# A change to a kernel

A Trainium2 kernel in Tile. Each change is traced through the code before it is run; then its result is given, and at the end why.

## The inputs

From the reference program:

~~~python
D_MODEL = 1024
BATCH = 1
SEQ = 512
DEPTH = 2
DA_HEADS = 4
DA_QK_DIM = 64
DA_V_DIM = 2 * DA_QK_DIM
DA_ROT_DIM = DA_QK_DIM // 4
ROPE_THETA = 500000.0
Q_BLOCK = 128
RET_HEADS = 4
RET_QK_DIM = 32
RET_V_DIM = 2 * RET_QK_DIM
RET_THETA = 10000.0
RET_CHUNK = 128
POOL_GROUPS = 4
POOL_DIM = 64
POOL_WINDOWS = (2, 4, 8, 16)
DA_WIDTH = DA_HEADS * DA_V_DIM
RET_WIDTH = RET_HEADS * RET_V_DIM
POOL_WIDTH = POOL_GROUPS * POOL_DIM
MIX_WIDTH = DA_WIDTH + RET_WIDTH + POOL_WIDTH
SPLIT_SIZES = (DA_HEADS * 2 * DA_QK_DIM, DA_HEADS * 2 * DA_QK_DIM, DA_WIDTH,
               RET_HEADS * RET_QK_DIM, RET_HEADS * RET_QK_DIM, RET_WIDTH, RET_WIDTH,
               POOL_WIDTH)
IN_WIDTH = 2560
D_FF = 2816
CONV_WIDTH = 3
EPS = 1e-6
HEAD_DIM = 64
N_HEADS_TOTAL = D_MODEL // HEAD_DIM
N_SB_HEADS = N_HEADS_TOTAL // 4
DIL_GROUPS = ((128, 1), (512, 4), (2048, 16))
N_DIL_GROUPS = len(DIL_GROUPS)
HEADS_PER_GROUP = (N_HEADS_TOTAL - N_SB_HEADS) // N_DIL_GROUPS
def setup_inputs(seed=0):
    out = dict(first_inputs(seed))
    for name, value in second_inputs(seed + 1).items():
        if name != "x":
            out[name + "_2"] = value
    return out
def setup_inputs(seed=0):
    import zlib
    import numpy as np
    out = dict(_drawn_inputs(seed))
    spreads = {}
    factors = {'norm_ffn1_2': 4.159, 'norm_mix_2': 3.731, 'norm_ffn2_2': 4.237}
    for name, (base, spread) in spreads.items():
        noise = np.random.default_rng([zlib.crc32(name.encode()), seed]).standard_normal(out[name].shape)
        drawn = base * np.exp(spread * noise) if base else spread * noise
        out[name] = __import__('jax').numpy.asarray(drawn.astype(out[name].dtype))
    for name, factor in factors.items():
        out[name] = (out[name] * factor).astype(out[name].dtype)
    return out
~~~

## The kernel

This version passes the check below. Parts that the changes do not touch are left out, as marked.

~~~python
import math
from contextlib import ExitStack
import ml_dtypes
import numpy as np
import concourse.bass as bass
import concourse.tile as tile
from concourse import mybir
from concourse._compat import with_exitstack
F32 = mybir.dt.float32
F32R = mybir.dt.float32r
BF = mybir.dt.bfloat16
AF = mybir.ActivationFunctionType
OP = mybir.AluOpType
AX = mybir.AxisListType.X
L = 2
D = 1024
T = 512
NT = T // 128
KD = D // 128
FF = 2816
KF = FF // 128
EPS = 1e-6
NEG = -1e30
CHUNK = 1024
MM3 = 640
STAGES = [(kind, l) for l in range(L) for kind in ("mix1", "mlp1")]
STAGES += [(kind, l) for l in range(L) for kind in ("ffn1", "mix2", "ffn2")]
N_CHUNKS = {"mix1": 20 + 8, "mlp1": 2 * KF + KF, "ffn1": 3 * KF, "ffn2": 3 * KF, "mix2": 40 + 4 + 8}
class Stream:
    def __init__(self, nc, raw_pool, split_pool, n_raw, n_split):
        self.nc, self.raw_pool, self.split_pool = nc, raw_pool, split_pool
        self.n_raw, self.n_split = n_raw, n_split
        self.specs, self.raw, self.parts = [], {}, {}
        self.loaded = self.split = self.taken = 0
        self.done = set()
        self.oldest = 0
    def load_ahead(self):
        while self.loaded < len(self.specs) and self.loaded - self.split < self.n_raw:
            t = self.raw_pool.tile([128, CHUNK], F32, name="wraw")
            self.nc.sync.dma_start(t, self.specs[self.loaded])
            self.raw[self.loaded] = t
            self.loaded += 1
    def split_ahead(self):
        while self.split < len(self.specs) and self.split - self.oldest < self.n_split:
            self.load_ahead()
            t = self.raw.pop(self.split)
            hi = self.split_pool.tile([128, CHUNK], F32R, name="whi")
            lo = self.split_pool.tile([128, CHUNK], F32R, name="wlo")
            self.nc.scalar.activation(hi, t, AF.Copy)
            self.nc.vector.tensor_sub(lo, t, hi.bitcast(F32))
            self.parts[self.split] = (hi, lo)
            self.split += 1
            self.load_ahead()
    def take(self):
        i = self.taken
        self.taken += 1
        self.split_ahead()
        return i, self.parts[i]
    def release(self, i):
        self.done.add(i)
        del self.parts[i]
        while self.oldest in self.done:
            self.done.remove(self.oldest)
            self.oldest += 1
        self.split_ahead()
class Block:
    def __init__(self, tc, ctx, a, out):
        self.tc, self.nc, self.a, self.out = tc, tc.nc, a, out
        pool = lambda name, bufs=1, **kw: ctx.enter_context(tc.tile_pool(name=name, bufs=bufs, **kw))
        self.const = pool("const")
        self.keep = pool("keep")
        self.small = pool("small", 4)
        self.gains = pool("gains", 2)
        self.sq = pool("sq", 1)
        raw, parts = pool("wraw", 3), pool("wparts", 4)
        self.psum = pool("psum", 4, space=bass.MemoryType.PSUM)
        ctx.enter_context(tc.manual_schedule())
        self.st = Stream(self.nc, raw, parts, 3, 4)
        self.bg, self.credit = [], 0.0
        self.pending, self.clock = [], 0.0
        self.dense_tag = "a"
    def tick(self, ns):
        self.clock += ns
        while self.pending and self.pending[0][0] <= self.clock:
            self.pending.pop(0)[1]()
        self.credit += ns
        while self.bg and self.credit > 0:
            try:
                self.credit -= next(self.bg[0])
            except StopIteration:
                self.bg.pop(0)
        if not self.bg:
            self.credit = min(self.credit, 0.0)
    def drain(self):
        while self.bg:
            for _ in self.bg.pop(0):
                pass
        self.credit = 0.0
    def bank(self, tag, name):
        return self.psum.tile([128, 512], F32, name=name, tag=tag)
    def flip(self):
        self.dense_tag = "b" if self.dense_tag == "a" else "a"
    def split_to(self, hi, lo, src, copy_from=None):
        self.nc.scalar.activation(hi, src, AF.Copy)
        self.nc.vector.tensor_sub(lo, src, hi.bitcast(F32))
    def rstd(self, out, ss, n):
        w = ss.shape[-1]
        self.nc.gpsimd.tensor_scalar(out, ss, 1.0 / n, EPS, op0=OP.mult, op1=OP.add)
        self.nc.gpsimd.tensor_tensor(out, out, self.mhalf[:, :w], op=OP.pow)
    def load_gain(self, src):
        g = self.gains.tile([128, D], F32, name="gain")
        self.nc.sync.dma_start(g, bass.AP(tensor=src.tensor, offset=src.offset, ap=[[0, 128], [1, D]]))
        return g
    def mm3a(self, ps, w, h, first, last):
        mm = self.nc.tensor.matmul
        mm(ps, w[0], h[0], start=first, stop=False)
        mm(ps, w[0], h[1], start=False, stop=False)
        mm(ps, w[1], h[0], start=False, stop=last)
    def mm3b(self, ps, h, w, first, last):
        mm = self.nc.tensor.matmul
        mm(ps, h[0], w[0], start=first, stop=False)
        mm(ps, h[0], w[1], start=False, stop=False)
        mm(ps, h[1], w[0], start=False, stop=last)
    def square_sum(self, acc, src, scale=1.0):
        s = self.sq.tile([128, 512], BF, name="sqs")
        self.nc.scalar.activation(s, src, AF.Square, scale=scale, accum_out=acc)
    def x_ready(self, t, n, ss):
        self.square_sum(ss[:, n:n + 1], self.X[:, t, n * 512:(n + 1) * 512])
    def new_h(self):
        self.H = (self.keep.tile([128, KD, T], F32R, name="h_hi"), self.keep.tile([128, KD, T], F32R, name="h_lo"))
    def scaled_rows(self, t, ss, gain):
        nc = self.nc
        r = self.small.tile([128, 2], F32, name="rs")
        nc.gpsimd.tensor_add(r[:, 0:1], ss[:, 0:1], ss[:, 1:2])
        self.rstd(r[:, 1:2], r[:, 0:1], D)
        parts = []
        for n in range(2):
            xn = self.small.tile([128, 512], F32, name="xn", bufs=4)
            nc.vector.scalar_tensor_tensor(xn, self.X[:, t, n * 512:(n + 1) * 512], r[:, 1:2],
                                           gain[:, n * 512:(n + 1) * 512], op0=OP.mult, op1=OP.mult)
            parts.append(xn)
        return parts
    def to_h(self, t, parts, tag):
        nc = self.nc
        for n in range(2):
            p = self.psum.tile([128, 4, 128], F32, name="ph", tag=tag)
            for j in range(4):
                nc.tensor.transpose(p[:, j, :], parts[n][:, j * 128:(j + 1) * 128], self.ident)
            hi = self.H[0][:, 4 * n:4 * n + 4, t * 128:(t + 1) * 128]
            lo = self.H[1][:, 4 * n:4 * n + 4, t * 128:(t + 1) * 128]
            self.split_to(hi, lo, p)
    def flush(self, n):
        while self.pending and n > 0:
            self.pending.pop(0)[1]()
            n -= 1
    def fm(self, evacs, halves=False):
        tag = self.dense_tag
        blocks = []
        groups = [evacs] if halves else [[e] for e in evacs]
        for group in groups:
            got = []
            for e in group:
                if not halves:
                    got.append((self.st.take(), self.bank(tag, "pa"), e))
            if halves:
                for h in range(2):
                    self.flush(2 if h == 0 else 4)
                    for j, e in enumerate(group):
                        if h == 0:
                            got.append((self.st.take(), self.bank(tag, "pa"), e))
                        (i, w), ps, _ = got[j]
                        c = slice(h * 256, (h + 1) * 256)
                        self.fm_block(ps, w, c, 256)
                        if h == 1:
                            self.st.release(i)
                            got[j][2](ps)
            else:
                for (i, w), ps, e in got:
                    self.fm_block(ps, w, slice(0, 512), 512)
                    self.st.release(i)
                    e(ps)
    def fm_block(self, ps, w, c, n):
        for k in range(KD):
            wk = [x[:, k * 128:(k + 1) * 128] for x in w]
            self.mm3a(ps[:, c], wk, [x[:, k, c] for x in self.H], k == 0, k == KD - 1)
            self.tick(MM3 * n / 512)
    def tm(self, nk, width, rows, evac, tag, tail=0):
        per = CHUNK // width
        n_chunks = nk // per
        head = max(0, n_chunks - tail)
        ps = [self.psum.tile([128, width], F32, name="pb", tag=tag) for _ in range(NT)]
        def one(w, k, t):
            j = k % per
            wk = [x[:, j * width:(j + 1) * width] for x in w]
            self.mm3b(ps[t], rows(k, t), wk, k == 0, k == nk - 1)
            self.tick(MM3 * width / 512)
        for c in range(head):
            i, w = self.st.take()
            for k in range(c * per, (c + 1) * per):
                for t in range(NT):
                    one(w, k, t)
            self.st.release(i)
        if head == n_chunks:
            for t in range(NT):
                evac(t, ps[t])
            return
        got = [self.st.take() for _ in range(head, n_chunks)]
        for t in range(NT):
            for c, (i, w) in enumerate(got):
                for k in range((head + c) * per, (head + c + 1) * per):
                    one(w, k, t)
                if t == NT - 1:
                    self.st.release(i)
            evac(t, ps[t])
    def finish(self, nk, rows, gain, scale=None, post=None, final=False):
        nc = self.nc
        first, last = self.dense_tag, ("b" if self.dense_tag == "a" else "a")
        ss = [self.small.tile([128, 2], F32, name=f"ss{t}", tag="ss", bufs=8) for t in range(NT)]
        if post is not None:
            y0 = [None] * NT
            ys = [self.small.tile([128, 4], F32, name=f"ys{t}", tag="ss", bufs=8) for t in range(NT)]
        def part0(t, ps):
            if post is None:
                x = self.X[:, t, :512]
                nc.vector.scalar_tensor_tensor(x, ps, scale, x, op0=OP.mult, op1=OP.add)
                self.x_ready(t, 0, ss[t])
            else:
                y0[t] = ps
                self.square_sum(ys[t][:, 0:1], ps)
        def part1(t, ps):
            if post is None:
                x = self.X[:, t, 512:]
                nc.vector.scalar_tensor_tensor(x, ps, scale, x, op0=OP.mult, op1=OP.add)
            else:
                self.square_sum(ys[t][:, 1:2], ps)
                nc.gpsimd.tensor_add(ys[t][:, 2:3], ys[t][:, 0:1], ys[t][:, 1:2])
                self.rstd(ys[t][:, 3:4], ys[t][:, 2:3], D)
                for n, src in ((0, y0[t]), (1, ps)):
                    x = self.X[:, t, n * 512:(n + 1) * 512]
                    z = self.phase.tile([128, 512], F32, name="z", tag=self.z_tag[0], bufs=self.z_tag[1])
                    nc.vector.scalar_tensor_tensor(z, src, ys[t][:, 3:4], post[:, n * 512:(n + 1) * 512],
                                                   op0=OP.mult, op1=OP.mult)
                    nc.vector.tensor_add(x, x, z)
                    if n == 0:
                        self.x_ready(t, 0, ss[t])
            self.x_ready(t, 1, ss[t])
            parts = self.scaled_rows(t, ss[t], gain)
            if final:
                for n in range(2):
                    nc.sync.dma_start(self.out[0, t * 128:(t + 1) * 128, n * 512:(n + 1) * 512], parts[n])
            else:
                self.pending.append((self.clock + 7000, lambda: self.to_h(t, parts, first)))
        self.tm(nk, 512, rows, part0, first, tail=2)
        if not final:
            self.new_h()
        self.tm(nk, 512, rows, part1, last, tail=4)
        self.dense_tag = last
    def begin(self, gain):
        nc = self.nc
        self.new_h()
        for t in range(NT):
            nc.sync.dma_start(self.X[:, t], self.a["x"][0, t * 128:(t + 1) * 128])
        rows = {}
        def chain(t):
            ss = self.small.tile([128, 2], F32, name="ss", tag="ss", bufs=8)
            for n in range(2):
                self.x_ready(t, n, ss)
            rows[t] = self.scaled_rows(t, ss, gain)
        def turn(t):
            self.to_h(t, rows.pop(t), "b")
            if t + 2 < NT:
                chain(t + 2)
        chain(0)
        chain(1)
        self.pending = [(math.inf, lambda t=t: turn(t)) for t in range(NT)]
    def mlp(self, conv, next_gain, final, post=None):
        nc = self.nc
        hid = (self.phase.tile([128, KF, T], F32R, name="hid_hi"), self.phase.tile([128, KF, T], F32R, name="hid_lo"))
        acts = {}
        def put(f, h):
            nc.scalar.activation(hid[0][:, f], h, AF.Copy)
            nc.vector.tensor_sub(hid[1][:, f], h, hid[0][:, f].bitcast(F32))
        def swiglu(i, ps):
            f, up = divmod(i, 2)
            if not up:
                g = self.phase.tile([128, 512], F32, name="act", bufs=3)
                nc.scalar.activation(g, ps, AF.Silu)
                acts[f] = g
            else:
                g = acts.pop(f)
                nc.vector.tensor_mul(g, g, ps)
                put(f, g)
        def conv_gelu(i, ps):
            f, val = divmod(i, 2)
            cw, cb = conv
            c = self.phase.tile([128, 512], F32, name="cv", tag="act", bufs=3)
            nc.scalar.activation(c, ps, AF.Identity, bias=cb[:, i:i + 1], scale=cw[:, 2, i:i + 1])
            for j, s in ((1, 1), (0, 2)):
                nc.vector.scalar_tensor_tensor(c[:, s:], ps[:, :T - s], cw[:, j, i:i + 1], c[:, s:],
                                               op0=OP.mult, op1=OP.add)
            if not val:
                nc.scalar.activation(c, c, AF.Gelu_apprx_tanh)
                acts[f] = c
            else:
                g = acts.pop(f)
                nc.gpsimd.tensor_mul(g, g, c)
                put(f, g)
        e = [lambda ps, i=i: (conv_gelu if conv else swiglu)(i, ps) for i in range(2 * KF)]
        self.fm(e[:4], halves=True)
        self.fm(e[4:])
        self.flip()
        rows = lambda k, t: [x[:, k, t * 128:(t + 1) * 128] for x in hid]
        self.finish(KF, rows, next_gain, scale=0.5, post=post, final=final)
    def mlp1(self, l, next_gain, final):
        nc, a = self.nc, self.a
        cw = self.phase.tile([128, 3, 2 * KF], F32, name="cw")
        cb = self.phase.tile([128, 2 * KF], F32, name="cb")
        nc.sync.dma_start(cw, a["conv_w"][l])
        nc.sync.dma_start(cb, a["conv_b"][l])
        post = self.load_gain(a["norm_mlp_post"][l])
        self.z_tag = ("act", 3)
        self.mlp((cw, cb), next_gain, final, post)
    def ffn(self, l, next_gain, final):
        self.mlp(None, next_gain, final)
    def scratch(self, name):
        return self.phase.tile([128, 512], F32, name=name, tag="scr", bufs=self.n_scr)
    def rope(self, out, ps, mask, cos, sin):
        nc = self.nc
        sh = self.scratch("sh")
        nc.vector.stream_shuffle(sh, ps, mask)
        nc.vector.tensor_mul(out, ps, cos)
        nc.gpsimd.tensor_mul(sh, sh, sin)
        nc.gpsimd.tensor_add(out, out, sh)
    ROPE16 = [i ^ 8 if i < 16 else i for i in range(32)]
    ROPE32 = [i ^ 16 for i in range(32)]
    def fm_parts(self, tag, bufs):
        return [self.phase.tile([128, T], F32R, name=f"{tag}_{s}", tag=tag, bufs=bufs) for s in ("hi", "lo")]
    def load_masks(self):
        self.bg_tag = "b" if self.dense_tag == "a" else "a"
        w = sum(n for _, n in BF_CONSTS)
        t = self.phase.tile([128, w], BF, name="masks")
        self.nc.sync.dma_start(t, self.a["c_bf"])
        at = 0
        for name, width in BF_CONSTS:
            setattr(self, name, t[:, at:at + width])
            at += width
    def mix1(self, l, next_gain, final):
        nc, a, ph = self.nc, self.a, self.phase
        self.n_scr = 10
        self.z_tag = ("scr", 10)
        lam_init = 0.8 - 0.6 * math.exp(-0.3 * l)
        load = nc.sync.dma_start
        self.load_masks()
        rope_da = ph.tile([128, 2, T], F32, name="rope_da", tag="rope")
        load(rope_da, a["c_rope16"])
        lams = ph.tile([128, 4, 64], F32, name="lams")
        for j, name in enumerate(("lambda_q1", "lambda_k1", "lambda_q2", "lambda_k2")):
            s = a[name][l]
            load(lams[:, j], bass.AP(tensor=s.tensor, offset=s.offset, ap=[[0, 128], [1, 64]]))
        cols = ph.tile([128, 8], F32, name="cols")
        load(cols, a["mix_cols"][l])
        pw = ph.tile([128, 2, 64], F32, name="pw")
        load(pw, a["pool_w"][l])
        band = ph.tile([128, 2, 4, 128], F32, name="band")
        load(band, a["c_band"])
        bprev = ph.tile([128, 4, 16], F32, name="bprev")
        load(bprev, a["c_bprev"])
        decay = ph.tile([128, 4, T], F32, name="decay")
        load(decay, a["c_decay"])
        post = self.load_gain(a["norm_mix_post"][l])
        lam = ph.tile([128, 8], F32, name="lam")
        nc.vector.tensor_mul(lams[:, 0], lams[:, 0], lams[:, 1])
        nc.vector.tensor_mul(lams[:, 2], lams[:, 2], lams[:, 3])
        nc.vector.reduce_sum(lam[:, 0:1], lams[:, 0], axis=AX)
        nc.vector.reduce_sum(lam[:, 1:2], lams[:, 2], axis=AX)
        nc.scalar.activation(lam[:, 2:4], lam[:, 0:2], AF.Exp)
        nc.vector.tensor_sub(lam[:, 4:5], lam[:, 3:4], lam[:, 2:3])
        nc.vector.tensor_scalar(lam[:, 5:6], lam[:, 4:5], -lam_init, None, op0=OP.add)
        neglam = lam[:, 5:6]
        nc.vector.tensor_scalar(cols[:, 0:1], cols[:, 0:1], 1.0 - lam_init, None, op0=OP.mult)
        fm = {}
        mix_da = [self.fm_parts("mda", 8) for _ in range(4)]
        v_da = ph.tile([128, NT, 512], F32, name="v_da", tag="v_da")
        vg = ph.tile([128, NT, 512], F32, name="vg")
        u = ph.tile([128, NT, 256], F32, name="u")
        def to_fm(name, mask, tab):
            def evac(ps):
                fm[name] = ph.tile([128, T], F32, name="fm" + name, tag="fm", bufs=10)
                self.rope(fm[name], ps, mask, tab()[:, 0], tab()[:, 1])
            return evac
        def to_tm(dst):
            def evac(t, ps):
                nc.scalar.activation(dst[:, t], ps, AF.Copy)
            return evac
        h_rows = lambda k, t: [x[:, k, t * 128:(t + 1) * 128] for x in self.H]
        da = lambda n: to_fm(n, self.ROPE16, lambda: rope_da)
        self.fm([da("q0"), da("k0"), da("q1"), da("k1")], halves=True)
        self.tm(KD, 512, h_rows, to_tm(v_da), self.dense_tag)
        fm_order = (("q2", "k2"), ("q3", "k3"))
        self.bg.append(self.diff_attention(fm, v_da, neglam, cols[:, 0:1], mix_da))
        for q, k in fm_order:
            self.fm([da(q), da(k)])
        rope_r = ph.tile([128, 2, T], F32, name="rope_r", tag="rope")
        load(rope_r, a["c_rope32"])
        ret = lambda n: to_fm(n, self.ROPE32, lambda: rope_r)
        self.fm([ret("qr"), ret("kr")])
        self.tm(KD, 512, h_rows, to_tm(vg), self.dense_tag)
        self.tm(KD, 256, h_rows, to_tm(u), self.dense_tag)
        self.drain()
        mix_rp = [self.fm_parts("fm", 10) for _ in range(4)]
        self.bg.append(self.retention(fm, vg, decay, cols[:, 2:4], mix_rp))
        self.bg.append(self.pooling(u, band, bprev, pw, cols[:, 4:6], mix_rp))
        self.drain()
        def rows(k, t):
            c = slice(t * 128, (t + 1) * 128)
            return [x[:, c] for x in (mix_da[k] if k < 4 else mix_rp[k - 4])]
        self.finish(KD, rows, next_gain, post=post, final=final)
    def diff_attention(self, fm, v, neglam, gcol, mix):
        nc = self.nc
        units = [(h, t) for h in range(4) for t in range(NT)]
        e, at, rec, o = {}, {}, {}, {}
        def scores(h, t):
            n = 128 * (t + 1)
            q, k = fm[f"q{h}"], fm[f"k{h}"]
            if t == 0:
                rec[h] = self.small.tile([128, NT, 2], F32, name="rec", bufs=3)
            st = self.small.tile([128, 8], F32, name="st")
            es = []
            for m in range(2):
                p = slice(64 * m, 64 * m + 64)
                ps = self.bank(self.bg_tag, "psc")
                d = ps[:, n - 128:n]
                nc.tensor.matmul(d, self.ident_bf, self.causal_qk, start=True, stop=False, skip_group_check=True)
                nc.tensor.matmul(ps[:, :n], q[p, n - 128:n], k[p, :n], start=False, stop=True, skip_group_check=True)
                nc.vector.reduce_max(st[:, m:m + 1], ps[:, :n], axis=AX, negate=True)
                es.append((ps, self.scratch("e")))
            nc.vector.tensor_scalar(st[:, 2:4], st[:, 0:2], 0.125, None, op0=OP.mult)
            for m in range(2):
                ps, x = es[m]
                nc.scalar.activation(x[:, :n], ps[:, :n], AF.Exp, bias=st[:, 2 + m:3 + m], scale=0.125,
                                     accum_out=st[:, 4 + m:5 + m])
            r = rec[h][:, t]
            nc.vector.reciprocal(r, st[:, 4:6])
            nc.vector.scalar_tensor_tensor(st[:, 6:7], r[:, 1:2], st[:, 4:5], neglam, op0=OP.mult, op1=OP.mult)
            x0, x1 = es[0][1], es[1][1]
            nc.vector.scalar_tensor_tensor(x0[:, :n], x1[:, :n], st[:, 6:7], x0[:, :n], op0=OP.mult, op1=OP.add)
            e[h, t] = x0
        def turn(h, t):
            n = 128 * (t + 1)
            x = e.pop((h, t))
            ps = self.bank(self.bg_tag, "pat")
            for b in range(t + 1):
                nc.tensor.transpose(ps[:, b * 128:(b + 1) * 128], x[:, b * 128:(b + 1) * 128], self.ident)
            y = self.scratch("at")
            nc.scalar.activation(y[:, :n], ps[:, :n], AF.Copy)
            at[h, t] = y
        def values(h, t):
            y = at.pop((h, t))
            if t == 0:
                o[h] = self.psum.tile([128, NT, 128], F32, name="po", tag=self.bg_tag)
            for b in range(t + 1):
                nc.tensor.matmul(o[h][:, t], y[:, b * 128:(b + 1) * 128], v[:, b, h * 128:(h + 1) * 128],
                                 start=b == 0, stop=b == t)
        def norm(h):
            x = self.scratch("on").rearrange("p (t d) -> p t d", t=NT)
            nc.vector.tensor_mul(x, o.pop(h), rec[h][:, :, 0:1].to_broadcast([128, NT, 128]))
            s = self.scratch("osq").rearrange("p (t d) -> p t d", t=NT)
            nc.gpsimd.tensor_mul(s, x, x)
            ms = self.small.tile([128, 2, NT], F32, name="oms")
            nc.vector.reduce_sum(ms[:, 0], s, axis=AX)
            self.rstd(ms[:, 1], ms[:, 0], 128)
            nc.gpsimd.tensor_mul(x, x, ms[:, 1, :, None].to_broadcast([128, NT, 128]))
            return x
        def store(h, x):
            ps = self.bank(self.bg_tag, "pot")
            for t in range(NT):
                nc.tensor.transpose(ps[:, t * 128:(t + 1) * 128], x[:, t], self.ident)
            self.split_scaled(mix[h], ps, gcol)
        normed = {}
        for i in range(len(units) + 4):
            if i < len(units):
                scores(*units[i])
                yield 1500
            if 1 <= i <= len(units):
                turn(*units[i - 1])
                yield 1500
# ... lines 487 to 497 left out
    def split_scaled(self, dst, ps, col):
        nc = self.nc
        nc.scalar.activation(dst[0], ps, AF.Identity, bias=0.0, scale=col)
        nc.vector.scalar_tensor_tensor(dst[1], ps, col, dst[0].bitcast(F32), op0=OP.mult, op1=OP.subtract)
    def retention(self, fm, vg, decay, gcols, mix):
# ... lines 503 to 505 left out
        o = [self.psum.tile([128, 2, 4, 64], F32, name=f"pr{j}", tag=self.bg_tag) for j in range(2)]
# ... lines 507 to 509 left out
        def scores(h, b):
            p = slice(32 * h, 32 * h + 32)
            n = T - 128 * b
            ps = self.bank(self.bg_tag, "prs")
            nc.tensor.matmul(ps[:, :n], k[p, b * 128:(b + 1) * 128], q[p, b * 128:], start=True, stop=True)
            x = self.scratch("sd")
            nc.vector.tensor_mul(x[:, :n], ps[:, :n], decay[:, h, :n])
            sd[h, b] = x
        def values(h, b):
            x = sd.pop((h, b))
            for t in range(b, NT):
                j = t // 2
                nc.tensor.matmul(o[j][:, t % 2, h], x[:, (t - b) * 128:(t - b + 1) * 128],
                                 vg[:, b, h * 64:(h + 1) * 64], start=j not in opened, stop=b == t,
                                 skip_group_check=True)
                opened.add(j)
# ... lines 526 to 532 left out
        for j in range(2):
            ps = o[j].rearrange("p t h d -> p (t h) d")
            st = self.small.tile([128, 4, 8], F32, name="rst", bufs=2)
# ... lines 536 to 587 left out
    def mix2(self, l, next_gain, final):
# ... lines 589 to 592 left out
        tri = ph.tile([128, 2, 128], F32, name="tri")
        load(tri, a["c_tri"])
        self.neg_tri, self.neg_ones = tri[:, 0], tri[:, 1]
        rope = ph.tile([128, 2, T], F32, name="rope")
        load(rope, a["c_rope16"])
        nc.scalar.preload_act_table_set("natural_log_exp_and_others")
        v = ph.tile([128, NT, 6, 3, 64], F32, name="v")
        nc.gpsimd.memset(v[:, :, :, 1], 1.0)
        v_sb = ph.tile([128, NT, 256], F32, name="v_sb")
        fm = {}
        new_fm = lambda name: ph.tile([128, T], F32, name="fm" + name, tag="fm", bufs=17)
        def dil(name):
            def evac(ps):
                fm[name] = new_fm(name)
                self.rope(fm[name], ps, self.ROPE16, rope[:, 0], rope[:, 1])
            return evac
        def plain(name, scale):
            def evac(ps):
                fm[name] = new_fm(name)
                nc.scalar.activation(fm[name], ps, AF.Copy, scale=scale)
            return evac
        def v_rows(g):
            def rows(k, t):
                return [self.tokens(x[:, k], g, t) for x in self.H]
            return rows
        def to_v(g):
            def evac(t, ps):
                nc.scalar.activation(v[:, t, 2 * g:2 * g + 2, 0::2], ps.rearrange("p (a b d) -> p a b d", a=2, b=2), AF.Copy)
            return evac
        def to_vsb(t, ps):
            nc.scalar.activation(v_sb[:, t], ps, AF.Copy)
        o_dil = (ph.tile([128, 2, T], F32R, name="od_hi"), ph.tile([128, 2, T], F32R, name="od_lo"))
        o_sb = (ph.tile([128, 2, T], F32R, name="os_hi"), ph.tile([128, 2, T], F32R, name="os_lo"))
# ... lines 626 to 659 left out
        rows = lambda k, t: [x[:, t * 128:(t + 1) * 128] for x in y[k]]
        self.finish(KD, rows, next_gain, scale=1.0, final=final)
    @staticmethod
    def tokens(x, g, t):
        return x[:, t::4] if g else x[:, t * 128:(t + 1) * 128]
    def dilated(self, half, fm, v, o_dil):
        nc = self.nc
        done = {}
        for s in range(2):
# ... lines 669 to 672 left out
            mx = self.small.tile([128, 3, 4], F32, name="mx", bufs=2)
# ... lines 674 to 676 left out
            ps = self.psum.tile([128, 2, 256], F32, name="pm0", tag=self.bg_tag)
# ... lines 678 to 681 left out
            ps = self.psum.tile([128, 3, 128], F32, name="pm1", tag=self.bg_tag)
# ... lines 683 to 689 left out
            for g, mask in ((1, self.causal_qk), (2, self.resid_qk)):
                ps = self.psum.tile([128, 4, 128], F32, name="pm2", tag=self.bg_tag)
# ... lines 692 to 707 left out
            for c in ((0, 1), (2, 3)):
                def fill(c=c):
                    w = [256, 256] if c[0] == 0 else [256, 128]
                    ps = self.bank(self.bg_tag, "pst")
                    off, segs = 0, []
                    for j, b in enumerate(c):
                        mm(ps[:, off:off + w[j]], self.ident_bf, self.window_kq[:, :w[j]], j == 0)
                        segs.append((off, w[j], b))
                        off += w[j]
                    for off_, n, b in segs:
# ... lines 718 to 721 left out
                    nc.scalar.activation(x[:, :off], x[:, :off], AF.Exp, scale=0.125)
                    return [(x[:, o_:o_ + n], b, 0, slice(b * 128, b * 128 + n)) for o_, n, b in segs]
                tiles.append(fill)
            for g, mask in ((1, self.causal_kq), (2, self.resid_kq)):
                def fill(g=g, mask=mask):
                    ps = self.psum.tile([128, 4, 128], F32, name="pst", tag=self.bg_tag)
                    mm(ps, self.ident_bf, mask[:, None, :].to_broadcast([128, 4, 128]), True)
                    for t in range(NT):
                        mm(ps[:, t], self.tokens(k[g], g, t), self.tokens(q[g], g, t), False)
                    x = self.scratch("es").rearrange("p (t i) -> p t i", t=4)
                    nc.vector.tensor_sub(x, ps, m.rearrange("p (i t) -> p t i", t=4))
                    nc.scalar.activation(x, x, AF.Exp, scale=0.125)
                    return [(x[:, t], t, g, None) for t in range(NT)]
                tiles.append(fill)
            po = self.bank(self.bg_tag, "pod")
            first = True
            queue = []
            for i in range(len(tiles) + 1):
                if i < len(tiles):
                    queue.append(tiles[i]())
                    yield 1500
                if i >= 1:
                    for x, t, g, cols in queue.pop(0):
                        lhsT = v[:, t, 2 * g + half, s:s + 2].rearrange("p a d -> p (a d)")
                        dst = po[:, cols] if g == 0 else self.tokens(po, g, t)
                        mm(dst, lhsT, x, first)
                        first = False
                    yield 1200
            done[s] = po
# ... lines 751 to 753 left out
            lo, hi = slice(0, 64), slice(64, 128)
            nc.vector.tensor_copy(den[p], po[hi if s == 0 else lo])
            nc.scalar.activation(num[p], po[p], AF.Copy)
            yield 600
# ... lines 758 to 761 left out
    def stick(self, fm, v, o_sb):
        nc = self.nc
        mm = lambda out, lhsT, rhs, first: nc.tensor.matmul(out, lhsT, rhs, start=first, stop=True,
                                                            skip_group_check=True)
        for h in range(4):
            c, s = divmod(h, 2)
# ... lines 768 to 775 left out
            for b in range(NT):
# ... lines 777 to 780 left out
                nc.scalar.activation(x[:, :n], x[:, :n], AF.Ln, bias=1.0)
                nc.vector.scalar_tensor_tensor(x[:, :n], z[b], 0.0, x[:, :n], op0=OP.max, op1=OP.add)
                sp.append(x[:, :n])
            yield 7000
            for b in range(NT):
# ... lines 786 to 789 left out
            for b in range(NT):
                n = T - 128 * b
                x = self.scratch("sw")
                nc.scalar.activation(x[:, :n], z[b], AF.Exp)
                w.append(x[:, :n])
            yield 5000
            if s == 0:
# ... lines 797 to 802 left out
GAIN = {"mix1": "norm_mix_pre", "mlp1": "norm_mlp_pre", "ffn1": "norm_ffn1_2", "mix2": "norm_mix_2", "ffn2": "norm_ffn2_2"}
@with_exitstack
def body(ctx, tc, a, out, stages):
    nc = tc.nc
    B = Block(tc, ctx, a, out)
    for kind, l in stages:
        B.st.specs += [a["w_" + kind][l, i] for i in range(N_CHUNKS[kind])]
    B.ident = B.const.tile([128, 128], F32, name="ident")
    nc.sync.dma_start(B.ident, a["c_ident"])
    B.mhalf = B.const.tile([128, 8], F32, name="mhalf")
    nc.vector.memset(B.mhalf, -0.5)
    B.X = B.const.tile([128, NT, D], F32, name="X")
    gains = [a[GAIN[kind]][l] for kind, l in stages] + [a["norm_final_2"]]
    B.begin(B.load_gain(gains[0]))
    for i, (kind, l) in enumerate(stages):
        with tc.tile_pool(name=f"ph{i}", bufs=1) as B.phase:
            gain = B.load_gain(gains[i + 1])
            f = B.ffn if kind in ("ffn1", "ffn2") else getattr(B, kind)
            f(l, gain, i == len(stages) - 1)
BF_CONSTS = [("ident_bf", 128), ("causal_qk", 128), ("resid_qk", 128), ("window_qk", 256),
             ("causal_kq", 128), ("resid_kq", 128), ("window_kq", 256), ("strict_kq", 128)]
def constants():
    c = {}
    i = np.arange(128)
    c["c_ident"] = np.eye(128, dtype=np.float32)
    q, k = i[:, None], i[None, :]
    masked = lambda ok: np.where(ok, 0.0, NEG)
    causal = masked(k <= q)
    resid = masked((k <= q) & (k % 4 == q % 4))
    window = np.concatenate([masked(k >= q), causal], axis=1)
    window_t = np.concatenate([causal.T, masked(k >= q).T], axis=1)
    strict_t = masked(k < q).T
    c["c_bf"] = np.concatenate([np.eye(128), causal, resid, window, causal.T, resid.T, window_t, strict_t],
                               axis=1).astype(ml_dtypes.bfloat16)
    c["c_tri"] = np.stack([-(q >= k).astype(np.float32), -np.ones((128, 128), np.float32)], axis=1)
    def rope(head, rot, theta):
        half = rot // 2
        inv = np.float32(theta) ** (-np.arange(0, rot, 2, dtype=np.float32) / np.float32(rot))
        ang = (np.arange(T, dtype=np.float32)[None, :] * inv.astype(np.float32)[:, None]).astype(np.float32)
        cos, sin = np.cos(ang.astype(np.float64)), np.sin(ang.astype(np.float64))
        tab = np.zeros((128, 2, T))
        tab[:, 0] = 1.0
        for p in range(128):
            d = p % head
            if d < rot:
                tab[p, 0] = cos[d % half]
                tab[p, 1] = -sin[d % half] if d < half else sin[d % half]
        return tab.astype(np.float32)
    c["c_rope16"] = rope(64, 16, 500000.0)
    c["c_rope32"] = rope(32, 32, 10000.0)
    log_g = np.log(1.0 - 2.0 ** (-5.0 - np.arange(4)))
    diff = np.arange(T)[None, :] - i[:, None]
    dec = np.where(diff >= 0, np.exp(np.maximum(diff, 0) * log_g[:, None, None]), 0.0) * 32 ** -0.5
    c["c_decay"] = np.ascontiguousarray(dec.transpose(1, 0, 2)).astype(np.float32)
    band = np.zeros((128, 2, 4, 128))
    prev = np.zeros((128, 4, 16))
    for g, w in enumerate((2, 4, 8, 16)):
        for first in range(2):
            for t in range(128):
                n = min(t + 1, w) if first == 0 else w
                band[max(0, t - w + 1):t + 1, first, g, t] = 1.0 / n
                band[t, first, g, t] -= 1.0
        for t in range(w - 1):
            prev[128 + t - w + 1:, g, t] = 1.0 / w
    c["c_band"], c["c_bprev"] = band.astype(np.float32), prev.astype(np.float32)
    return c
def tiles_a(w):
    n = w.shape[2] // 128
    return w.reshape(L, KD, 128, n, 128).transpose(0, 3, 2, 1, 4).reshape(L, n, 128, CHUNK)
def tiles_b(w, width):
    per = CHUNK // width
    k, n = w.shape[1] // (128 * per), w.shape[2] // width
    return w.reshape(L, k, per, 128, n, width).transpose(0, 4, 1, 3, 2, 5).reshape(L, n * k, 128, CHUNK)
def arrange(inp):
    a = {}
    for name in ("x", "norm_mix_pre", "norm_mix_post", "lambda_q1", "lambda_k1", "lambda_q2", "lambda_k2",
                 "norm_mlp_pre", "norm_mlp_post", "norm_ffn1_2", "norm_mix_2", "norm_ffn2_2", "norm_final_2"):
        a[name] = np.ascontiguousarray(inp[name])
    w = inp["w_in"]
    fa, order = tiles_a(w), []
    for h in (0, 1):
        order += [fa[:, h:h + 1], fa[:, 4 + h:5 + h]]
    order.append(tiles_b(w[:, :, 1024:1536], 512))
    for h in (2, 3):
        order += [fa[:, h:h + 1], fa[:, 4 + h:5 + h]]
    order += [fa[:, 12:14], tiles_b(w[:, :, 1792:2304], 512), tiles_b(w[:, :, 2304:], 256)]
    a["w_mix1"] = np.concatenate(order + [tiles_b(inp["w_out"], 512)], axis=1)
    def pairs(g, u):
        return np.stack([tiles_a(g), tiles_a(u)], axis=2).reshape(L, 2 * KF, 128, CHUNK)
    up = inp["w_up"]
    a["w_mlp1"] = np.concatenate([pairs(up[:, :, :FF], up[:, :, FF:]), tiles_b(inp["w_down"], 512)], axis=1)
# ... lines 894 to 897 left out
    fa, order = tiles_a(w), []
    take = lambda n: order.append(fa[:, n:n + 1])
    for n in (0, 2, 4, 6, 8, 10):
        take(n)
    order += [tiles_b(w[:, :, 1536 + 256 * g:1792 + 256 * g], 256) for g in range(3)]
    for n in (1, 3, 5, 7, 9, 11, 18, 19, 20, 21):
        take(n)
    order.append(tiles_b(w[:, :, 2816:3072], 256))
    for n in range(24, 40):
        take(n)
    both = np.stack([inp["w_proj_dil_2"], inp["w_proj_sb_2"]], axis=1).reshape(L, 2, 2, 128, 4, 2, 128)
    order.append(both.transpose(0, 4, 3, 5, 1, 2, 6).reshape(L, 4, 128, CHUNK))
    a["w_mix2"] = np.concatenate(order + [tiles_b(inp["w_out_2"], 512)], axis=1)
    cw = inp["conv_w"].reshape(L, 3, 2, KF, 128).transpose(0, 4, 1, 3, 2)
# ... lines 912 to 920 left out
    a.update(constants())
    return a
def kernel(**inputs):
    import concourse.bacc as bacc
    from concourse.bass_utils import run_bass_kernel_spmd
    arrays = arrange({k: np.asarray(v) for k, v in inputs.items()})
    nc = bacc.Bacc("TRN2", target_bir_lowering=False, num_devices=1)
    a = {name: nc.dram_tensor(name, x.shape, mybir.dt.from_np(x.dtype), kind="ExternalInput").ap()
         for name, x in arrays.items()}
    out = nc.dram_tensor("out", (1, T, D), F32, kind="ExternalOutput").ap()
    with tile.TileContext(nc) as tc:
        body(tc, a, out, STAGES)
    r = run_bass_kernel_spmd(nc, [arrays], core_ids=[0])
    return r.results[0]["out"]
~~~

## The check

Each version is built for the chip and then run in the instruction-level simulator with its race detector on. The run must end, and the outputs must be finite and agree with the reference within bounds. A version can fail by a data race, a semaphore race, a deadlock, NaN or inf, wrong values, a read of memory that it has not written, or a refusal by the build. The simulator fills memory that was never written with NaN and refuses most reads of bytes that still belong to an earlier tile. Tile gives a tile its slot at its first write; tiles of one tag take their slots in the order in which the code first writes them, while other ready work may be reordered; a deadlock over slots is found when the kernel is built. The race detector takes semaphore waits and drains, with what follows from them, as order. Queue order serves between TensorE's matmuls and transposes, except in the row-tile case below; on another engine it does not order a compute instruction's write after an earlier compute instruction's read, whatever the distance. It also counts as data races, when nothing orders them, two engines on one PSUM bank and 32-partition quadrant, reads included; two matmuls from different row tiles of one tiling mode into one bank and quadrant; and two Pool instructions in which different Q7 cores both read or both write the same 16 partitions, the cores being counted from each operand's start partition. A wait on an engine's compute instruction covers its earlier compute instructions. Most reads of SBUF or PSUM bytes last written under another tensor's name are refused, padding included.

## Change 1, to the kernel above

~~~diff
--- before.py
+++ after.py
@@ -82,7 +82,7 @@
     def tick(self, ns):
         self.clock += ns
         while self.pending and self.pending[0][0] <= self.clock:
-            self.pending.pop(0)[1]()
+            self.pending.pop(0)[2]()
         self.credit += ns
         while self.bg and self.credit > 0:
             try:
@@ -128,16 +128,17 @@
         self.square_sum(ss[:, n:n + 1], self.X[:, t, n * 512:(n + 1) * 512])
     def new_h(self):
         self.H = (self.keep.tile([128, KD, T], F32R, name="h_hi"), self.keep.tile([128, KD, T], F32R, name="h_lo"))
-    def scaled_rows(self, t, ss, gain):
-        nc = self.nc
+    def x_rstd(self, ss):
         r = self.small.tile([128, 2], F32, name="rs")
-        nc.gpsimd.tensor_add(r[:, 0:1], ss[:, 0:1], ss[:, 1:2])
+        self.nc.gpsimd.tensor_add(r[:, 0:1], ss[:, 0:1], ss[:, 1:2])
         self.rstd(r[:, 1:2], r[:, 0:1], D)
+        return r[:, 1:2]
+    def scaled_rows(self, t, r, gain):
         parts = []
         for n in range(2):
             xn = self.small.tile([128, 512], F32, name="xn", bufs=4)
-            nc.vector.scalar_tensor_tensor(xn, self.X[:, t, n * 512:(n + 1) * 512], r[:, 1:2],
-                                           gain[:, n * 512:(n + 1) * 512], op0=OP.mult, op1=OP.mult)
+            self.nc.vector.scalar_tensor_tensor(xn, self.X[:, t, n * 512:(n + 1) * 512], r,
+                                                gain[:, n * 512:(n + 1) * 512], op0=OP.mult, op1=OP.mult)
             parts.append(xn)
         return parts
     def to_h(self, t, parts, tag):
@@ -149,10 +150,15 @@
             hi = self.H[0][:, 4 * n:4 * n + 4, t * 128:(t + 1) * 128]
             lo = self.H[1][:, 4 * n:4 * n + 4, t * 128:(t + 1) * 128]
             self.split_to(hi, lo, p)
-    def flush(self, n):
-        while self.pending and n > 0:
-            self.pending.pop(0)[1]()
-            n -= 1
+    def later(self, ns, t, f):
+        self.pending.append((self.clock + ns, t, f))
+        self.pending.sort(key=lambda x: x[0])
+    def flush(self, t):
+        while True:
+            i = next((i for i, x in enumerate(self.pending) if x[1] <= t), None)
+            if i is None:
+                return
+            self.pending.pop(i)[2]()
     def fm(self, evacs, halves=False):
         tag = self.dense_tag
         blocks = []
@@ -164,7 +170,7 @@
                     got.append((self.st.take(), self.bank(tag, "pa"), e))
             if halves:
                 for h in range(2):
-                    self.flush(2 if h == 0 else 4)
+                    self.flush(2 * h + 1)
                     for j, e in enumerate(group):
                         if h == 0:
                             got.append((self.st.take(), self.bank(tag, "pa"), e))
@@ -209,9 +215,11 @@
             for c, (i, w) in enumerate(got):
                 for k in range((head + c) * per, (head + c + 1) * per):
                     one(w, k, t)
-                if t == NT - 1:
+                if t == NT - 1 and c < 2:
                     self.st.release(i)
             evac(t, ps[t])
+        for i, w in got[2:]:
+            self.st.release(i)
     def finish(self, nk, rows, gain, scale=None, post=None, final=False):
         nc = self.nc
         first, last = self.dense_tag, ("b" if self.dense_tag == "a" else "a")
@@ -231,10 +239,12 @@
             if post is None:
                 x = self.X[:, t, 512:]
                 nc.vector.scalar_tensor_tensor(x, ps, scale, x, op0=OP.mult, op1=OP.add)
-            else:
-                self.square_sum(ys[t][:, 1:2], ps)
-                nc.gpsimd.tensor_add(ys[t][:, 2:3], ys[t][:, 0:1], ys[t][:, 1:2])
-                self.rstd(ys[t][:, 3:4], ys[t][:, 2:3], D)
+                normed(t)
+                return
+            self.square_sum(ys[t][:, 1:2], ps)
+            nc.gpsimd.tensor_add(ys[t][:, 2:3], ys[t][:, 0:1], ys[t][:, 1:2])
+            self.rstd(ys[t][:, 3:4], ys[t][:, 2:3], D)
+            def add():
                 for n, src in ((0, y0[t]), (1, ps)):
                     x = self.X[:, t, n * 512:(n + 1) * 512]
                     z = self.phase.tile([128, 512], F32, name="z", tag=self.z_tag[0], bufs=self.z_tag[1])
@@ -243,18 +253,26 @@
                     nc.vector.tensor_add(x, x, z)
                     if n == 0:
                         self.x_ready(t, 0, ss[t])
+                normed(t)
+            self.later(1600, t, add)
+        def normed(t):
             self.x_ready(t, 1, ss[t])
-            parts = self.scaled_rows(t, ss[t], gain)
-            if final:
-                for n in range(2):
-                    nc.sync.dma_start(self.out[0, t * 128:(t + 1) * 128, n * 512:(n + 1) * 512], parts[n])
-            else:
-                self.pending.append((self.clock + 7000, lambda: self.to_h(t, parts, first)))
+            r = self.x_rstd(ss[t])
+            def rows_of_h():
+                parts = self.scaled_rows(t, r, gain)
+                if final:
+                    for n in range(2):
+                        nc.sync.dma_start(self.out[0, t * 128:(t + 1) * 128, n * 512:(n + 1) * 512], parts[n])
+                else:
+                    self.later(1600, t, lambda: self.to_h(t, parts, first))
+            self.later(1800, t, rows_of_h)
         self.tm(nk, 512, rows, part0, first, tail=2)
         if not final:
             self.new_h()
         self.tm(nk, 512, rows, part1, last, tail=4)
         self.dense_tag = last
+        if final:
+            self.flush(NT)
     def begin(self, gain):
         nc = self.nc
         self.new_h()
@@ -265,14 +283,15 @@
             ss = self.small.tile([128, 2], F32, name="ss", tag="ss", bufs=8)
             for n in range(2):
                 self.x_ready(t, n, ss)
-            rows[t] = self.scaled_rows(t, ss, gain)
+            rows[t] = self.scaled_rows(t, self.x_rstd(ss), gain)
         def turn(t):
             self.to_h(t, rows.pop(t), "b")
             if t + 2 < NT:
                 chain(t + 2)
         chain(0)
         chain(1)
-        self.pending = [(math.inf, lambda t=t: turn(t)) for t in range(NT)]
+        for t in range(NT):
+            self.later(math.inf, t, lambda t=t: turn(t))
     def mlp(self, conv, next_gain, final, post=None):
         nc = self.nc
         hid = (self.phase.tile([128, KF, T], F32R, name="hid_hi"), self.phase.tile([128, KF, T], F32R, name="hid_lo"))
~~~

### Trace

1. The hunks in order.
 - `tick`: calls element 2 of a pending entry.
 - `scaled_rows`: split into `x_rstd` (tag "rs", `small`, 4 slots) and `scaled_rows(t, r, gain)` (tag "xn", 4 slots).
 - `flush(n)` becomes `later(ns, t, f)` and `flush(t)`, which selects by row block.
 - `fm`: `self.flush(2 * h + 1)`.
 - `tm`: the chunks of `got[2:]` are released after the last `evac`.
 - `part1`: with `post`, the reads of `y0[t]`, `ps` and `post` move into `add`, 1600 ns later.
 - `normed`: the read of `gain` moves into `rows_of_h`, 1800 ns later; `to_h` follows 1600 ns after that.
 - `finish`: `flush(NT)` when final.
 - `begin`: uses `x_rstd` and `later(math.inf, ...)`.

2. `tick`, `later`, `flush`. All entries are now triples made by `later`, and every caller takes index 2. `flush(1)` runs entries with t of 0 or 1, including those they add; `flush(3)` runs all four. In `begin`, four entries at inf keep their order under the stable sort. `flush(1)` runs `turn(0)` with `chain(2)`, then `turn(1)` with `chain(3)`, as `flush(2)` did. `fm_block` with h=0 reads columns 0 to 255, which are blocks 0 and 1; h=1 reads blocks 2 and 3 after `flush(3)`. No H column is read before it is written.

3. `x_rstd`. `r[:, 1:2]` is an AP on the same "rs" tile; Pool writes it in `rstd`, and the Vector instruction reads it as a pointer scalar. Legal operands, tracked dependency, and at most about two live of the four "rs" slots.

4. Timing in `finish`. With nk=22, per=2, there are 11 chunks, and tail=4 gives 8 products per t in the tail, 5120 ns. With nk=8 all 4 chunks are tail, also 5120 ns. Let E_t be the time of evac(t). With `post`, `add(t)` fires at the third tick, E_t+1920; `rows_of_h` at E_t+3840; `to_h` at E_t+5760, that is 640 ns into the next block. For t=0 and 1 this falls inside `tm`. For t=3 nothing ticks after `evac(3, ...)`, so at return the list holds `to_h(2)` and `add(3)`; `rows_of_h(3)` has not been queued yet.

5. PSUM slots. `to_h(0)` needs two tiles of tag `first` before `add(1)` is issued. Does it deadlock? `y0[0]` is released by `add(0)`. The n=0 tile takes that slot, and its split reads precede the n=1 transposes in code, so the n=1 tile can take it again. One free slot suffices. In the next stage the "pa" tiles use tag `last`: three slots come from ps[0..2], and the fourth waits for ps[3], read in `add(3)`. `add(3)` is due within block 0 of `fm` (fifth tick of 320 ns), before the fourth "pa" tile's first write. Closed.

6. Weights. At t=3 two chunks are released before `evac` and two after. After that `split - oldest` is 4 again, with 3 raw tiles ahead, so the next stage's first four chunks are loaded and split before its first line. The h=0 pass takes exactly those four and releases none, so it needs no weight DMA issued later.

7. `self.phase` and `self.z_tag` in a late `add(3)`. They are read at call time, so z lands in the next stage's pool. mix1 to mlp1: tag "act", 3. mlp1 to mix1: "scr", 10. mlp1 to ffn1: `z_tag` stays ("act", 3), which matches swiglu's "act" tiles. Shape [128, 512] F32 in every case. No closed pool is used.

8. The gains pool: `self.gains = pool("gains", 2)`, one tag "gain". The old `part1(3)` read `post` and `gain` before `finish` returned. Now their last reads, in `add(3)` and `rows_of_h(3)`, are issued in the next stage, after `gain = B.load_gain(gains[i + 1])` in `body`. At that line, after a stage with `post`, both slots are held: one by that stage's `gain`, the other by its `post`. The new load on the sync queue has to wait for one of those late reads. Is a cycle formed?

9. Stage 0 to 1 (mix1 to mlp1). The blocked load is followed on sync by cw, cb and the new `post`. No Vector or Scalar instruction of mlp1 before `add(3)` reads cw or cb; the first reader is `conv_gelu`, called at h=1. TensorE has its four chunks. `add(3)` runs, frees `post`, and the load proceeds; `rows_of_h(3)` frees the other slot. It completes.

10. Stage 1 to 2 (mlp1 l=0 to mix1 l=1). The blocked `load_gain` is followed on the same sync queue by masks, rope_da and `load(lams[:, j], ...)`. mix1 then issues on Vector `nc.vector.tensor_mul(lams[:, 0], lams[:, 0], lams[:, 1])`, and the rest of the `lam` chain, before `self.fm([da("q0"), ...], halves=True)`. `add(3)` is issued only inside that `fm`, at its fifth tick: `flush(1)` skips t=3. So in code order:
 - sync: the gain load waits for `post` or `gain` of stage 1 to be released, and the lams loads stand behind it;
 - Vector: the lams multiply waits for the lams loads, and the `scalar_tensor_tensor` of `add(3)` stands behind it;
 - release of `post` needs `add(3)`; release of the older `gain` needs `rows_of_h(3)`, which comes later still.
 The cycle is closed. The Trainium skill's PSUM page gives VectorE's queue as strict FIFO, so the late add cannot overtake the multiply once queued behind it.

11. Can another order escape? Ready work may be reordered, and an order that puts the lams and cols loads before the gain load, or `add(3)` before the lams multiply, would break the cycle. `ctx.enter_context(tc.manual_schedule())` and the hand-made clock suggest that each engine keeps the code's order, but the printed lines do not define it. A similar early load exists at the start: `post` of stage 0 waits for `g0`, read by `chain(3)`. There the lams and cols loads precede that load on sync, so no cycle forms in per-engine code order. That case does not show that reordering takes place.

12. Remaining places. ffn stages have no `post`; their `rows_of_h(3)` reads `gain` late, but only one slot is then held by it, and the other is free for the next load. At the end, `flush(NT)` emits the output rows still pending. diff_attention, mix2 and others are left out in part, and the finding does not rest on them.

13. Forecast. Values, PSUM banks and tags hold in the steps above. The fault met first is the slot cycle over "gain" at the entry to the second mix1: the gain load, the lams loads, the lams multiply and `add(3)` wait on each other. A deadlock found by the build is expected; the doubt is whether the scheduler moves ready work past the blocked load.

Verdict before the run: it deadlocks (chance of passing: 27 in 100).

### Result

The version deadlocked.

~~~text
DeadlockException: Deadlock detected!
Tile gain_4739 (needed by I-4740, InstDMACopy from kernel.py::112) is waiting for a slot of tag 'gain' (without tag= or offset=, a tile's tag is its name) of pool 'gains' (bufs=2); all of that tag's slots are held by gain_2167, gain_2173.
If the tiles on a line above must be live at the same time, raise bufs= for their tag or give some of them another tag.
  line 950, in kernel: with tile.TileContext(nc) as tc:
~~~

## Trying a fix

Step 10 found this fault. gain_2167 and gain_2173 match the gain and post of the first mlp1; gain_4739 is the load that body issues on entering the second mix1. A repair must keep that load from standing ahead of the lams loads while both slots await late reads.

~~~diff
--- before.py
+++ after.py
@@ -223,4 +223,5 @@
     def finish(self, nk, rows, gain, scale=None, post=None, final=False):
         nc = self.nc
+        gain = self.load_gain(gain)
         first, last = self.dense_tag, ("b" if self.dense_tag == "a" else "a")
         ss = [self.small.tile([128, 2], F32, name=f"ss{t}", tag="ss", bufs=8) for t in range(NT)]
@@ -836,7 +837,6 @@
     for i, (kind, l) in enumerate(stages):
         with tc.tile_pool(name=f"ph{i}", bufs=1) as B.phase:
-            gain = B.load_gain(gains[i + 1])
             f = B.ffn if kind in ("ffn1", "ffn2") else getattr(B, kind)
-            f(l, gain, i == len(stages) - 1)
+            f(l, gains[i + 1], i == len(stages) - 1)
 BF_CONSTS = [("ident_bf", 128), ("causal_qk", 128), ("resid_qk", 128), ("window_qk", 256),
              ("causal_kq", 128), ("resid_kq", 128), ("window_kq", 256), ("strict_kq", 128)]
~~~

The next gain is loaded in finish, after the old late reads were issued. At entry only post waits: in mix1 it stands behind the lams loads, in mlp1 behind cw and cb, and four split chunks carry TensorE to add(3). The two slots stay, so no space is added. The doubts are a use of next_gain in left-out mix2 lines and a hidden fault in the late add or in PSUM. A pass is likely. Chance of passing: 80 in 100.

The patched version passed the check.

The run confirms that loading the gain in `finish` removes the deadlock; it was on the simulator, not on a chip. The patch cures the fault for the check and keeps every deferred read. It gives up the gain's load at stage entry, now issued before the first `tm` of `finish`. The `post` loads in mix1 and mlp1 stay early; their waits fall behind the lams, cw and cb loads. The fear about left-out mix2 lines did not come true. The sentence before the patch that begins "A repair must" is too strict: by step 11, `add(3)` before the lams multiply would also break the cycle; the message also names a larger `bufs=`, which was not run.

## Why change 1 failed

The deciding rule is in the message: a tile waits while all slots of its tag are held. Where each engine keeps the code's order, a load placed before the reads that free its slot is safe only if nothing those reads stand behind needs that load or a later item of the load's queue, directly or through another engine. Before the change, `part1` issued its reads of `post` and `gain` before `finish` returned, so the load in `body` waited only for instructions already issued.

On a chip. The build stops while the instructions are being ordered, so no program exists and nothing reaches a chip.

The trace in hindsight. The forecast was right, by the real cause. Step 10 decided it, and step 8 had found both slots held. The ticks of step 4 (1920, 3840, 5760) and the fifth 320 ns tick of step 5 recount correctly.

The result settles the doubt of step 11: the order was not rearranged out of the cycle. Step 11 inferred the effect of `tc.manual_schedule()`, which the printed lines do not define. Step 9 agrees too: the tiles held fit mlp1 of l=0, so ordering had passed the mix1 to mlp1 boundary. The patched version still lets a `post` load wait for a late read at stage entry, and it passed. The trace named no second fault, and the run showed none.

To carry over. When a change defers the last reads of a pooled tile past the end of a stage, check whether the next stage's load into that tag is issued before those reads, and whether that load, or anything queued behind it, is needed, directly or through another engine, by what stands ahead of those reads.
